# A change to a kernel

A Trainium2 kernel in raw Bass. Each change is traced through the code before it is run; then its result is given, and at the end why.

## The inputs

From the reference program:

~~~python
D_MODEL = 1024
BATCH = 1
SEQ = 256
DEPTH = 2
A_WIDTH = D_MODEL // 2
A_HEAD_DIM = 128
A_HEADS = A_WIDTH // A_HEAD_DIM
A_CHUNK = 64
B_WIDTH = D_MODEL - A_WIDTH
B_HEAD_DIM = 64
B_HEADS = B_WIDTH // B_HEAD_DIM
B_CONFIGS = ((128, 1), (512, 4), (2048, 16))
EVEN_IN = 5 * A_WIDTH + 3 * B_WIDTH
C_HEADS = 8
C_HEAD_DIM = D_MODEL // C_HEADS // 2
C_Q_BLOCK = 128
ODD_IN = 3 * D_MODEL
D_FF = 2816
N_EXPERTS = 8
TOP_K = 2
ROPE_THETA = 10000.0
LN_EPS = 1e-5
RMS_EPS = 1e-5
MASK_VALUE = -1e30
MIN_FORGET = 1e-30
DEEPNORM_ALPHA = (2 * DEPTH) ** 0.25
DEEPNORM_BETA = (8 * DEPTH) ** -0.25
N_EVEN = (DEPTH + 1) // 2
N_ODD = DEPTH // 2
F32 = jnp.float32
kernel_name = 'hybrid_hgrn2_dilated_diffattn_moe_encoder'
_drawn_inputs = setup_inputs
def setup_inputs(seed: int = 0) -> dict:
    key = jax.random.key(seed)
    keys = iter(jax.random.split(key, 32))
    D = D_MODEL
    beta = DEEPNORM_BETA
    def normal(shape, scale):
        return jax.random.normal(next(keys), shape, F32) * scale
    def gain(shape):
        return 1.0 + normal(shape, 0.02)
    even_cols = jnp.concatenate([jnp.ones((3 * A_WIDTH,), F32), jnp.full((A_WIDTH,), beta, F32),
                                 jnp.ones((A_WIDTH + 2 * B_WIDTH,), F32), jnp.full((B_WIDTH,), beta, F32)])
    odd_cols = jnp.concatenate([jnp.ones((2 * D,), F32), jnp.full((D,), beta, F32)])
    return {
        'x': normal((BATCH, SEQ, D), 1.0),
        'ev_w_in': normal((N_EVEN, D, EVEN_IN), D ** -0.5) * even_cols,
        'ev_lb_logits': normal((N_EVEN, A_WIDTH), 0.5),
        'ev_hgrn_norm': gain((N_EVEN, A_HEAD_DIM)),
        'ev_w_out': normal((N_EVEN, D, D), beta * D ** -0.5),
        'ev_ln1_g': gain((N_EVEN, D)),
        'ev_ln1_b': normal((N_EVEN, D), 0.02),
        'ev_w1': normal((N_EVEN, D, D_FF), beta * D ** -0.5),
        'ev_w3': normal((N_EVEN, D, D_FF), beta * D ** -0.5),
        'ev_w2': normal((N_EVEN, D_FF, D), beta * D_FF ** -0.5),
        'ev_ln2_g': gain((N_EVEN, D)),
        'ev_ln2_b': normal((N_EVEN, D), 0.02),
        'od_w_in': normal((N_ODD, D, ODD_IN), D ** -0.5) * odd_cols,
        'od_lambda': normal((N_ODD, 4, C_HEAD_DIM), 0.1),
        'od_subln': gain((N_ODD, 2 * C_HEAD_DIM)),
        'od_w_out': normal((N_ODD, D, D), beta * D ** -0.5),
        'od_ln1_g': gain((N_ODD, D)),
        'od_ln1_b': normal((N_ODD, D), 0.02),
        'od_router': normal((N_ODD, D, N_EXPERTS), D ** -0.5),
        'od_w1': normal((N_ODD, N_EXPERTS, D, D_FF), beta * D ** -0.5),
        'od_w3': normal((N_ODD, N_EXPERTS, D, D_FF), beta * D ** -0.5),
        'od_w2': normal((N_ODD, N_EXPERTS, D_FF, D), beta * D_FF ** -0.5),
        'od_ln2_g': gain((N_ODD, D)),
        'od_ln2_b': normal((N_ODD, D), 0.02),
    }
def setup_inputs(seed=0):
    import zlib
    import numpy as np
    out = dict(_drawn_inputs(seed))
    spreads = {}
    factors = {'ev_hgrn_norm': 8.0,
     'ev_ln2_g': 2.701,
     'od_lambda': 8.0,
     'od_subln': 37.427,
     'od_ln1_g': 7.564,
     'od_ln1_b': 16.445,
     'od_ln2_g': 22.649,
     'od_ln2_b': 23.264,
     'ev_ln2_b': 2.831}
    for name, (base, spread) in spreads.items():
        noise = np.random.default_rng([zlib.crc32(name.encode()), seed]).standard_normal(out[name].shape)
        drawn = base * np.exp(spread * noise) if base else spread * noise
        out[name] = __import__('jax').numpy.asarray(drawn.astype(out[name].dtype))
    for name, factor in factors.items():
        out[name] = (out[name] * factor).astype(out[name].dtype)
    return out
~~~

## The kernel

This version passes the check below. Parts that the changes do not touch are left out, as marked.

~~~python
import math
from contextlib import ExitStack
import numpy as np
import concourse.bass as bass
from concourse import mybir
ALU = mybir.AluOpType
ACT = mybir.ActivationFunctionType
AX_X = mybir.AxisListType.X
F32 = mybir.dt.float32
F32R = mybir.dt.float32r
U8 = mybir.dt.uint8
I32 = mybir.dt.int32
P = 128
S, D = 256, 1024
NT = S // P
# ... lines 16 to 21 left out
NE = 8
# ... lines 23 to 33 left out
NU = 352
UB = FF // NU
TILE = 1536
GT = 4
RAW = 2 * GT
G_SQ = [(2, NB)] * GT
G_UP = [(4, NU)] * GT
# ... lines 41 to 59 left out
def constants():
    pos = np.arange(S)
# ... lines 62 to 73 left out
    before = np.broadcast_to((e[None, :] < e[:, None]).astype(np.float32).reshape(1, -1), (P, NE * NE))
    return {
        "levels": np.concatenate([level_matrices(), level_masks()], 1),
        "band": np.ascontiguousarray(bias.reshape(NT, P, S).transpose(1, 0, 2)).reshape(P, -1),
# ... lines 78 to 81 left out
def trunk(nc, a, c, out):
    with ExitStack() as ctx:
        sem = lambda name: ctx.enter_context(nc.semaphore(name))
# ... lines 85 to 87 left out
        def at(name, shape, dt=F32, offset=None):
            size = int(np.prod(shape[1:])) * (1 if dt == U8 else 4)
            here = cur[0] if offset is None else offset
            if offset is None:
# ... lines 92 to 101 left out
        xT_hi = own("xT_hi", [P, KD, S], F32R)
        xT_lo = own("xT_lo", [P, KD, S], F32R)
        small = own("small", [P, 3, P])
        ident, earlier, slots = small[:, 0, :], small[:, 1, :], small[:, 2, :]
        rope = own("rope", [P, NT, 2, BD // 2])
        stat = own("stat", [P, NT, 2, 6])
        mv = own("mv", [P, NT, 2])
# ... lines 109 to 111 left out
        before = own("before", [P, NE, NE])
# ... lines 113 to 118 left out
        band, o = at("band", [P, NT, S], F32, o)
        ropeT, _ = at("ropeT", [P, 2, 512], F32, o)
# ... lines 121 to 126 left out
        qk2 = [at(f"qk2_{i}", [P, 2, 2, S], F32, oA + i * 4096)[0] for i in range(2)]
        hT, oC = at("hgT", [P, 3, AH, S], F32, oB)
        ATo, oD = at("ATo", [P, AH, 2, P], F32, oC)
        ATd = proj[:, :, ZB:ZB + 512].rearrange("p t (h c) -> p t h c", h=AH)
        qkT, q1 = at("qkT", [P, 8, S], F32, oB)
        zP = [at(f"zP{i}", [P, NT, S], F32, q1 + 2048 * i)[0] for i in range(2)]
        pT = [at(f"pT{i}", [P, NT, S], F32, q1 + 4096 + 2048 * i)[0] for i in range(2)]
        hnorm, oF = at("hnorm", [P, AD], F32, max(oD, q1 + 8192))
        zP.append(at("zP2", [P, NT, S], F32, oF)[0])
# ... lines 136 to 140 left out
        hT_hi, f2 = at("hT_hi", [P, KF, S], F32R, f1)
        hT_lo, f3 = at("hT_lo", [P, KF, S], F32R, f2)
# ... lines 143 to 148 left out
        qkT2, d2 = at("qkT2", [P, 16, S], F32, d1)
        eP = [at(f"eP{i}", [P, 2, NT, S], F32, d2 + 4096 * i)[0] for i in range(2)]
        aP = [at(f"aP{i}", [P, NT, S], F32, d2 + 8192 + 2048 * i)[0] for i in range(2)]
        aT = [at(f"aT{i}", [P, NT, S], F32, d2 + 12288 + 2048 * i)[0] for i in range(2)]
# ... lines 153 to 171 left out
        pick, m9 = at("pick", [P, NT, P], F32, m8)
        put, m11 = at("put", [P, S], F32R, m9)
        y_hi, m12 = at("y_hi", [P, D], F32R, m11)
        y_lo, m13 = at("y_lo", [P, D], F32R, m12)
        xT_f, m14 = at("xT_f", [P, KD, S], F32, m5)
        route, m16 = at("route", [P, 12, NT, NE], F32, m13)
        cmp, m17 = at("cmp", [P, 2, NT, NE, NE], F32, m16)
        ones, m19 = at("ones", [P, P], F32, m17)
        seat, m20 = at("seat", [P, NT, 2 * NE], F32, m19)
        gate_col, m21 = at("gate_col", [P, NT], F32, m20)
        slot_gate, m22 = at("slot_gate", [P, 1], F32, m21)
        more, m23 = at("more", [P, 1], I32, m22)
# ... lines 184 to 189 left out
        rows, _ = at("rows", [P, D], F32, m27)
# ... lines 191 to 193 left out
        psum = ctx.enter_context(nc.psum_tensor("psum", [P, 8, 512], F32))
        raw_full = [sem(f"raw_full{i}") for i in range(RAW)]
        late_full = sem("late_full")
        hi_done, lo_done, tile_used = sem("hi_done"), sem("lo_done"), sem("tile_used")
        const_in, small_in, band_in, lb_in = sem("const_in"), sem("small_in"), sem("band_in"), sem("lb_in")
        x_in = [sem(f"x_in{t}") for t in range(NT)]
        lev_in, vec_in, gain_in, rope_in = (sem(n) for n in ("lev_in", "vec_in", "gain_in", "rope_in"))
        dve_link, pool_link = sem("dve_link"), sem("pool_link")
        t_ps, t_hi, t_lo = sem("t_ps"), sem("t_hi"), sem("t_lo")
        in_act, in_dve = sem("in_act"), sem("in_dve")
        ln_mv, ln_rstd = sem("ln_mv"), sem("ln_rstd")
        ln_done0, ln_done1, mix_done = sem("ln_done0"), sem("ln_done1"), sem("mix_done")
        up_silu, up_h = sem("up_silu"), sem("up_h")
        ht_ps, ht_hi, ht_lo = sem("ht_ps"), sem("ht_hi"), sem("ht_lo")
        g_sig, g_k, g_f, g_ln, g_hi, g_lo, g_lev = (sem(n) for n in ("g_sig", "g_k", "g_f", "g_ln", "g_hi", "g_lo", "g_lev"))
        gate_c = sem("gate_c")
        lb_e, lb_d = sem("lb_e"), sem("lb_d")
        rope_done = sem("rope_done")
        bt_ps, bt_act, bt_dve = sem("bt_ps"), sem("bt_act"), sem("bt_dve")
        b_s, b_nm, b_p, b_n, b_tp, b_te, b_av = (sem(n) for n in ("b_s", "b_nm", "b_p", "b_n", "b_tp", "b_te", "b_av"))
        ht2_ps, ht2_act, ht2_dve = sem("ht2_ps"), sem("ht2_act"), sem("ht2_dve")
        e_ps, e_exp, e_qk, s_ps, s_ev, o_ps = (sem(n) for n in ("e_ps", "e_exp", "e_qk", "s_ps", "s_ev", "o_ps"))
        r_sq, r_ms, r_rs = (sem(n) for n in ("r_sq", "r_ms", "r_rs"))
        rope2_pool = sem("rope2_pool")
        h_ms, h_pw = sem("h_ms"), sem("h_pw")
        lam_x = sem("lam_x")
# ... lines 220 to 227 stand in the diff
            sem(n) for n in ("m_silu", "m_h", "m_tp", "m_thi", "m_tlo", "m_yhi", "m_ylo", "m_sc", "m_acc"))
        on_kept, heads_out = sem("on_kept"), sem("heads_out")
        ones_set, sub_in, lm_in, lam_s = sem("ones_set"), sem("sub_in"), sem("lm_in"), sem("lam_s")
        rows_done, out_sent = sem("rows_done"), sem("out_sent")
        def turned_at(i):
            return 4 * i if i < 2 else 4 * i - 2
        def moved_at(i):
            return 4 * i if i < 2 else 4 * i + 2
        def pair_rows(xT, p, odd):
            return xT[64 * odd:64 * odd + 64, 4 + p, :]
        def pair_bank(p, odd):
            return psum[64 * odd:64 * odd + 64, 6 + p % 2, S * odd:S * odd + S]
        def by_bank(xT, b):
            return xT[:, 4 * (b % 2):4 * (b % 2) + 4, (b // 2) * P:(b // 2 + 1) * P]
# ... lines 242 to 248 left out
        def split_hi(act, q, par, shapes, js=range(GT), first=False, in_late=False, after_late=False, into=whi, since=1):
            for j in js:
# ... lines 251 to 259 left out
        def split_lo(dve, q, par, shapes, js=range(GT), in_late=False, high=whi, into=wlo):
            for j in js:
                kc, n = shapes[j]
                dve.wait_ge(hi_done, 2 * GT * q + GT * par + j + 1)
                src = late[j] if in_late else raw[GT * par + j]
                nc.vector.tensor_tensor(into[j][:, 0:kc * n], src[:, 0:kc * n],
                                        high[j][:, 0:kc * n].bitcast(F32), ALU.subtract).then_inc(lo_done, 1)
# ... lines 267 to 289 left out
        def sq_src(w, b):
            return [w[:, 2 * j:2 * j + 2, bass.ds(b * NB, NB)] for j in range(GT)]
        def up_src(w1, w3, b):
            return [w[:, 4 * j:4 * j + 4, bass.ds(b * NU, NU)] for w in (w1, w3) for j in range(2)]
        def dn_src(w2, half, part):
            return [w2[:, k0:k0 + kc, half * NB:(half + 1) * NB] for k0, (kc, _) in zip(DN_K0[part], G_DN[part])]
# ... lines 296 to 298 left out
        def up_src_e(e, b):
            return [w[:, bass.ds(e, 1), 4 * j:4 * j + 4, bass.ds(b * NU, NU)].rearrange("p e k n -> p (e k) n")
                    for w in (m_w1, m_w3) for j in range(2)]
        def dn_src_e(e, half, part):
            return [m_w2[:, bass.ds(e, 1), k0:k0 + kc, half * NB:(half + 1) * NB].rearrange("p e k n -> p (e k) n")
                    for k0, (kc, _) in zip(DN_K0[part], G_DN[part])]
        TURNS = [(0, 4, 6, 3), (4, 4, 7, 4), (8, 4, 6, 5), (12, 4, 7, 6), (16, 3, 6, 7), (19, 3, 3, None)]
        TURN_AFTER = {after: g for g, (_, _, _, after) in enumerate(TURNS) if after is not None}
# ... lines 307 to 316 left out
        def q_moe(n):
            return Q_MOE + 6 * n
        def up_group(n, b):
            return q_moe(n) + b // 2, b % 2
        def up_shapes(b):
            return G_UP if b < UB else G_DN[0]
        block = ctx.enter_context(nc.Block())
        @block.sync
        def _(sp):
            sp.dma_start(ident, c["small"][:, 0:P]).then_inc(const_in, 16)
# ... lines 327 to 335 left out
            with sp.Fori(0, 4) as q:
                for par in range(2):
                    load_group(sp, Q_UP + q, par, G_UP, up_src(w_1, w_3, 2 * q + par))
# ... lines 339 to 346 left out
            def load_up(n, e, first):
                with sp.Fori(first, 4) as q:
                    for par in range(2):
                        load_group(sp, q_moe(n) + q, par, G_UP, up_src_e(e, 2 * q + par))
            def load_down(n, e, groups=4):
                for half, part in ((0, 0), (0, 1), (1, 0), (1, 1))[:groups]:
                    load_group(sp, q_moe(n) + 4 + half, part, G_DN[part], dn_src_e(e, half, part))
            for par in range(2):
                load_group(sp, Q_MOE, par, G_UP, up_src_e(0, par))
# ... lines 356 to 366 left out
            sp.wait_ge(more_set, 1)
            flag = sp.value_load(more[0:1, 0:1], min_val=0, max_val=1)
# ... lines 369 to 377 left out
        def _(pool):
            n_link = [0]
            def link(ins):
                n_link[0] += 1
                ins.then_inc(pool_link, 1)
                pool.wait_ge(pool_link, n_link[0])
# ... lines 384 to 389 left out
            def rsqrt(dst, src, scale):
                link(nc.gpsimd.tensor_scalar(dst, src, scale, EPS, ALU.mult, ALU.add))
                return nc.gpsimd.tensor_tensor(dst, dst, neg_half[:, 0:dst.shape[1]], ALU.pow)
            def ln_rsqrt(i):
                for t in range(NT):
                    pool.wait_ge(ln_mv, NT * i + t + 1)
                    rsqrt(ln_rs[:, t:t + 1], mv[:, t, 1:2], 1.0).then_inc(ln_rstd, 1)
            def rotate(src, t, tmp, done):
# ... lines 398 to 404 left out
                cos = rope[:, t, 0:1, :].broadcast_to([P, n, 32])
                sin = rope[:, t, 1:2, :].broadcast_to([P, n, 32])
                nc.gpsimd.tensor_tensor(A, both, cos, ALU.mult)
                link(nc.gpsimd.tensor_tensor(B, both, sin, ALU.mult))
                nc.gpsimd.tensor_tensor(half[:, :, 0, :], Ah[:, :, 0, :], Bh[:, :, 1, :], ALU.subtract).then_inc(done, 1)
                nc.gpsimd.tensor_tensor(half[:, :, 1, :], Ah[:, :, 1, :], Bh[:, :, 0, :], ALU.add).then_inc(done, 1)
# ... lines 411 to 423 left out
            for t in range(NT):
                link(nc.gpsimd.tensor_tensor(proj[:, t, GA:GA + 512], proj[:, t, GA:GA + 512],
                                             sga[:, t, :], ALU.mult))
                v = proj[:, t, GA:GA + 512].rearrange("p (h c) -> p h c", h=AH)
                nc.gpsimd.tensor_tensor(v, v, hnorm[:, None, :].broadcast_to([P, AH, AD]), ALU.mult).then_inc(gate_c, 1)
# ... lines 429 to 436 left out
            def rms_heads(r, on, gain, dst):
# ... lines 438 to 441 left out
                nc.gpsimd.tensor_tensor(dst.rearrange("p t (h c) -> p t h c", h=4), on, gain, ALU.mult).then_inc(heads_out, 1)
# ... lines 443 to 447 left out
            pool.dma_start(sent[P:NE * P, :].rearrange("(r p) d -> p r d", p=P),
                           rows[:, None, :].broadcast_to([P, NE - 1, D])).then_inc(zero_out, 16)
# ... lines 450 to 479 left out
            def load_rows(e):
                if e > 1:
                    pool.wait_ge(m_ga, 2 * e)
# ... lines 483 to 490 left out
            pool.wait_ge(m_ga, 2 * NE)
            for i in range(2 * NT):
                if i >= 2:
                    pool.wait_ge(back_used, i - 1)
                pool.indirect_dma_start(y_out[:] if i % 2 else rows[:], None, done_rows,
                                        bass.IndirectOffsetOnAxis(ap=row_from[:, i:i + 1], axis=0)).then_inc(back_in1 if i % 2 else back_in0, 16)
            ln_rsqrt(3)
        @block.scalar
        def _(act):
# ... lines 500 to 503 left out
            def keep_square(sq, on, ready, value):
                act.wait_ge(ready, value)
                nc.scalar.copy(on, psum[:, 6:8, :].rearrange("p t (h c) -> p t h c", h=4)).then_inc(on_kept, 1)
                act.wait_ge(on_kept, 1 if on is on0 else 2)
# ... lines 508 to 510 left out
            def in_block(q, par, dst, col, nxt, to_end=True):
                split_hi(act, *nxt, G_SQ, js=EARLY)
                act.wait_ge(tile_used, group_used(q, par))
                nc.scalar.copy(dst[:, 0, bass.ds(col, NB)], psum[:, 2 * par, :]).then_inc(in_act, 1)
# ... lines 515 to 678 left out
            nc.scalar.activation(route[:, 4], route[:, 3], ACT.Exp).then_inc(m_ex, 1)
            def gather_hi(n):
                for b in range(2):
                    act.wait_ge(m_ga, 2 * n + b + 1)
                    nc.scalar.copy(xe_hi[:, 4 * b:4 * b + 4, :].rearrange("p k s -> p (k s)"), psum[:, 4 + b, :]).then_inc(m_ga_hi, 1)
            def keep_map(n):
                act.wait_ge(m_gt, n - NE + 2)
                nc.scalar.copy(put[:], psum[:, 6, 2 * P:4 * P]).then_inc(m_put_r, 1)
                nc.scalar.copy(slot_gate[:], psum[:, 6, 0:1]).then_inc(m_put_r, 1)
            def turn_hi(n, g):
                k0, kc, bank, _ = TURNS[g]
                act.wait_ge(m_tp, 6 * n + g + 1)
                nc.scalar.copy(hTe_hi[:, k0:k0 + kc, :].rearrange("p k s -> p (k s)"), psum[:, bank, 0:kc * P]).then_inc(m_thi, 1)
            def block_e(n, b, again=False):
                split_hi(act, *up_group(n, b + 1), up_shapes(b + 1), js=EARLY, after_late=again)
                act.wait_ge(tile_used, group_used(*up_group(n, b)))
                act.wait_ge(m_h, 8 * n + b + 1)
                nc.scalar.activation(silu_e[:, b % 2, :], psum[:, 2 * (b % 2), 0:NU], ACT.Silu).then_inc(m_silu, 1)
                split_hi(act, *up_group(n, b + 1), up_shapes(b + 1), js=LATE, after_late=again)
            def expert(n, last, again=False):
# ... lines 699 to 710 left out
                for half in range(2):
# ... lines 712 to 717 left out
                    if last:
                        act.wait_ge(m_put_r, 2 * (n - NE + 2))
# ... lines 720 to 730 left out
            act.wait_ge(more_set, 1)
# ... lines 732 to 740 left out
        def _(dve):
            n_link = [0]
            def link(ins):
                n_link[0] += 1
                ins.then_inc(dve_link, 1)
                dve.wait_ge(dve_link, n_link[0])
# ... lines 747 to 755 left out
            def mean_var(t):
                nc.vector.bn_aggr(mv[:, t, :], stat[:, t, :, :].rearrange("p a b -> p (a b)")).then_inc(ln_mv, 1)
            def normalize(i, t):
# ... lines 759 to 763 left out
                nc.vector.scalar_tensor_tensor(v, v, ln_rs[:, t:t + 1], gains[:, 1, :], ALU.mult,
                                               ALU.add).then_inc(ln_done1 if t else ln_done0, 1)
# ... lines 766 to 788 left out
            def sum_squares(r, sq):
                dve.wait_ge(r_sq, r + 1)
                nc.vector.tensor_reduce(vec[:, 32:40].rearrange("p (t h) -> p t h", h=4), sq, AX_X, ALU.add).then_inc(r_ms, 1)
            transposed_lo(0)
            split_lo(dve, Q_IN, 0, G_SQ)
            def in_block(q, par, dst, col, nxt, to_end=True):
                split_lo(dve, *nxt, G_SQ, js=EARLY)
                dve.wait_ge(tile_used, group_used(q, par))
                nc.vector.tensor_copy(dst[:, 1, bass.ds(col, NB)], psum[:, 2 * par + 1, :]).then_inc(in_dve, 1)
# ... lines 798 to 821 left out
            nc.vector.tensor_tensor(sBv, sBv, one_lb, ALU.mult).then_inc(g_k, 1)
# ... lines 823 to 839 left out
            def scale_pair(n):
# ... lines 841 to 859 left out
                for out_, in_, e, f in ((Qn, q_, Ef, 1), (Qn, q_, Eb, 0), (Kn, kf, Ef, 0), (Kn, kb, Eb, 1)):
                    ins = nc.vector.tensor_tensor(out_[:, :, :, f, :], in_[:, :, :, f, :], e[:, :, :, f, :], ALU.mult)
                ins.then_inc(e_qk, 1)
            def keep_scores(n):
# ... lines 864 to 867 left out
                for h in range(2):
                    ins = nc.vector.copy_predicated(kept(n)[:, h, :, :], masks[:, level - 2:level - 1, :].broadcast_to([P, 2, P]), src[:, h, :, :])
# ... lines 870 to 881 left out
            def b_logits(h):
# ... lines 883 to 886 left out
                link(nc.vector.scalar_tensor_tensor(z[:].rearrange("p t s -> p (t s)"), psum[:, h % 4, :],
                                                    BD ** -0.5, band[:].rearrange("p t s -> p (t s)"), ALU.mult, ALU.add))
                link(nc.vector.tensor_reduce(vec[:, 2 * h:2 * h + 2], z[:], AX_X, ALU.max))
                nc.vector.tensor_scalar(vec[:, 16 + 2 * h:18 + 2 * h], vec[:, 2 * h:2 * h + 2], -1.0, None,
                                        ALU.mult).then_inc(b_nm, 1)
            def b_normal(h):
                dve.wait_ge(b_p, 2 * h + 2)
                link(nc.vector.reciprocal(vec[:, 64 + 2 * h:66 + 2 * h], vec[:, 48 + 2 * h:50 + 2 * h]))
                for t in range(NT):
                    z = zP[h % 3][:, t, :]
                    ins = nc.vector.tensor_scalar(z, z, vec[:, 64 + 2 * h + t:65 + 2 * h + t], None, ALU.mult)
# ... lines 898 to 919 left out
            split_lo(dve, Q_OUT, 1, G_SQ, js=(0,), high=ah0, into=al0)
            split_lo(dve, Q_OUT, 1, G_SQ, js=(1, 2, 3), high=ah0, into=al0)
            split_lo(dve, Q_UP, 0, G_UP, js=EARLY)
# ... lines 923 to 925 left out
            split_lo(dve, Q_UP, 0, G_UP, js=LATE)
            end_and_begin(0, Q_OUT, 2)
            def up_blocks(q, last=False):
                for par in range(2):
                    nxt = (Q_UP + q, 1, G_UP) if par == 0 else (Q_DN, 0, G_DN[0]) if last else (Q_UP + q + 1, 0, G_UP)
                    split_lo(dve, *nxt, js=EARLY)
                    b = 2 * q + par
                    dve.wait_ge(up_silu, b + 1)
                    nc.vector.tensor_tensor(h_nat[:, :, bass.ds(b * NU, NU)], silu[:],
                                            psum[:, 4 * par + 2:4 * par + 4, 0:NU], ALU.mult).then_inc(up_h, 1)
                    split_lo(dve, *nxt, js=LATE)
# ... lines 937 to 947 left out
            split_lo(dve, Q_DN, 1, G_DN[1])
            for g in range(6, 11):
                hidden_lo(g)
            split_lo(dve, Q_DN + 1, 0, G_DN[0])
# ... lines 952 to 956 left out
            split_lo(dve, Q_DN + 1, 1, G_DN[1], high=ah1, into=al1)
            split_lo(dve, Q_IN2, 0, G_SQ, js=EARLY)
# ... lines 959 to 964 left out
            link(nc.vector.tensor_tensor(lam4[:, :, 0, :], lam4[:, :, 0, :], lam4[:, :, 1, :], ALU.mult))
            nc.vector.tensor_reduce(vec[:, 88:90], lam4[:, :, 0, :], AX_X, ALU.add).then_inc(lam_s, 1)
            dve.wait_ge(sub_in, 16)
            link(nc.vector.tensor_scalar(sub[:], sub[:], 1.0 - LAMBDA_INIT, None, ALU.mult))
# ... lines 969 to 979 left out
            link(nc.vector.tensor_scalar(vec[:, 92:93], vec[:, 92:93], -LAMBDA_INIT, None, ALU.add))
            def map_max(h):
                p = h % 2
                dve.wait_ge(c_s, h + 1)
                link(nc.vector.tensor_reduce(vec[:, 4 * p:4 * p + 4],
                                             psum[:, 2 * p:2 * p + 2, :].rearrange("p m (t s) -> p (m t) s", t=2), AX_X, ALU.max))
                nc.vector.tensor_scalar(vec[:, 16 + 4 * p:20 + 4 * p], vec[:, 4 * p:4 * p + 4], -(CD ** -0.5), None,
                                        ALU.mult).then_inc(c_mx, 1)
            def combine(h):
# ... lines 989 to 992 left out
                link(nc.vector.reciprocal(rden[:, h, :], den[:, h, :]))
                link(nc.vector.scalar_tensor_tensor(cmap[:, h, :], rden[:, h, 2:4], vec[:, 92:93], den[:, h, 0:2], ALU.mult, ALU.mult))
                for t in range(NT):
                    ins = nc.vector.scalar_tensor_tensor(aP[p][:, t, :], eP[p][:, 1, t, :], cmap[:, h, t:t + 1],
                                                         eP[p][:, 0, t, :], ALU.mult, ALU.add)
                ins.then_inc(c_a, 1)
            def mean_squares(g):
                dve.wait_ge(r_sq, 2 + 2 * g)
                r0 = rden[:, 4 * g:4 * g + 4, 0:2].rearrange("p h t -> p t h")
                nc.vector.tensor_tensor(hrs[:, g], r0, r0, ALU.mult)
                link(nc.vector.tensor_reduce(hms[:, g], sq2, AX_X, ALU.add))
                nc.vector.tensor_tensor(hms[:, g], hms[:, g], hrs[:, g], ALU.mult).then_inc(h_ms, 1)
            def normal_heads(g):
                dve.wait_ge(h_pw, g + 1)
                r0 = rden[:, 4 * g:4 * g + 4, 0:2].rearrange("p h t -> p t h")
                link(nc.vector.tensor_tensor(hrs[:, g], hrs[:, g], r0, ALU.mult))
                for t in range(NT):
                    for h in range(4):
                        col = g * 512 + h * 128
                        values = psum[:, 6 + t, h * 128:h * 128 + 128] if g else on2[:, t, h, :]
                        ins = nc.vector.scalar_tensor_tensor(proj2[:, t, col:col + 128], values, hrs[:, g, t, h:h + 1], sub[:],
                                                             ALU.mult, ALU.mult)
# ... lines 1015 to 1023 left out
                combine(h)
                if h + 2 < CH:
                    map_max(h + 2)
                if h == 5:
                    mean_squares(0)
            normal_heads(0)
            mixed_lo(0)
            mean_squares(1)
            normal_heads(1)
            mixed_lo(1)
            split_lo(dve, Q_OUT2, 1, G_SQ)
            dve.wait_ge(tile_used, group_used(Q_OUT2, 0))
            for t in range(NT):
                residual(0, 0, t)
            end_of_stage(2, Q_OUT2, 2, (q_moe(0), 0, G_UP))
# ... lines 1039 to 1045 stand in the diff
            both = lambda i: cmp[:, i].rearrange("p t a b -> p (t a b)")
            other = route[:, LG, :, None, :].broadcast_to([P, NT, NE, NE])
            mine = route[:, LG, :, :, None].broadcast_to([P, NT, NE, NE])
            nc.vector.tensor_tensor(cmp[:, 0], other, mine, ALU.is_gt)
            link(nc.vector.tensor_tensor(cmp[:, 1], other, mine, ALU.is_equal))
            link(nc.vector.tensor_tensor(cmp[:, 1], cmp[:, 1], before[:, None, :, :].broadcast_to([P, NT, NE, NE]), ALU.mult))
            link(nc.vector.tensor_tensor(both(0), both(0), both(1), ALU.add))
            flat = lambda i: route[:, i].rearrange("p t e -> p (t e)")
            link(nc.vector.tensor_reduce(flat(GTR), cmp[:, 0].rearrange("p t a b -> p (t a) b"), AX_X, ALU.add))
            nc.vector.tensor_scalar(flat(SEL), flat(GTR), 2.0, None, ALU.is_lt).then_inc(m_sel, 1)
# ... lines 1056 to 1076 stand in the diff
                    dve.wait_ge(m_ga_hi, 2 * n + b + 1)
                    dst = slice(4 * b, 4 * b + 4)
                    nc.vector.tensor_tensor(xe_lo[:, dst, :].rearrange("p k s -> p (k s)"), psum[:, 4 + b, :],
                                            xe_hi[:, dst, :].rearrange("p k s -> p (k s)").bitcast(F32),
                                            ALU.subtract).then_inc(m_ga_lo, 1)
            def turn_lo(n, g):
                k0, kc, bank, _ = TURNS[g]
                dve.wait_ge(m_thi, 6 * n + g + 1)
                nc.vector.tensor_tensor(hTe_lo[:, k0:k0 + kc, :].rearrange("p k s -> p (k s)"), psum[:, bank, 0:kc * P],
                                        hTe_hi[:, k0:k0 + kc, :].rearrange("p k s -> p (k s)").bitcast(F32),
                                        ALU.subtract).then_inc(m_tlo, 1)
            def block_e(n, b):
                split_lo(dve, *up_group(n, b + 1), up_shapes(b + 1), js=EARLY)
                dve.wait_ge(m_silu, 8 * n + b + 1)
                nc.vector.tensor_tensor(h_e[:, b * NU:(b + 1) * NU], silu_e[:, b % 2, :], psum[:, 2 * (b % 2) + 1, 0:NU],
                                        ALU.mult).then_inc(m_h, 1)
                split_lo(dve, *up_group(n, b + 1), up_shapes(b + 1), js=LATE)
            def add_half(n, half):
                cols = slice(half * NB, (half + 1) * NB)
                dve.wait_ge(m_sc, 2 * (n - NE + 1) + half + 1)
                nc.vector.tensor_tensor(x[:, :, cols], x[:, :, cols], psum[:, 4 + 2 * half:6 + 2 * half, :],
                                        ALU.add).then_inc(m_acc, 1)
            def statistics(half):
                dve.wait_ge(m_acc, 2 + half)
                for t in range(NT):
                    nc.vector.bn_stats(stat[:, t, half, :], x[:, t, half * NB:(half + 1) * NB])
            def add_rows(i):
# ... lines 1104 to 1107 left out
                nc.vector.scalar_tensor_tensor(x[:, t, :], y_out[:] if i % 2 else rows[:], disp[:, 1, i:i + 1], x[:, t, :],
                                               ALU.mult, ALU.add).then_inc(back_used, 1)
            def expert(n, e, last, end=False):
                q0 = q_moe(n)
                if end:
                    pick_tokens(n, e)
# ... lines 1114 to 1119 left out
                if not last:
                    gather_lo(n + 1)
                turn_lo(n, 5)
                split_lo(dve, q0 + 4, 1, G_DN[1])
                split_lo(dve, q0 + 5, 0, G_DN[0])
                for half in range(2):
                    if half:
                        split_lo(dve, q0 + 5, 1, G_DN[1], in_late=end)
                        if last:
                            if end:
                                dve.wait_ge(back_used, 2 * NT)
                            add_half(n, 0)
                        if end:
                            statistics(0)
                        if not last:
                            split_lo(dve, q0 + 6, 0, G_UP)
                    if last:
                        cols = slice(half * NB, (half + 1) * NB)
                        dve.wait_ge(m_yhi, 2 * n + half + 1)
                        nc.vector.scalar_tensor_tensor(y_lo[:, cols], psum[:, 2 * half, :], slot_gate[:],
                                                       y_hi[:, cols].bitcast(F32), ALU.mult, ALU.subtract).then_inc(m_ylo, 1)
                if last:
# ... lines 1142 to 1148 stand in the diff
            link(nc.vector.tensor_tensor(flat(ROW), flat(ROW), flat(POS), ALU.add))
            link(nc.vector.tensor_tensor(route[:, ROW], route[:, ROW], route[:, EB, 0:1, :].broadcast_to([P, NT, NE]), ALU.add))
            def by_rank(plane, i):
                for r in range(2):
                    ins = nc.vector.scalar_tensor_tensor(flat(R0 + r), flat(GTR), float(r), flat(plane), ALU.is_equal, ALU.mult)
                link(ins)
                link(nc.vector.tensor_reduce(disp[:, i, :], route[:, R0:R0 + 2].rearrange("p r t e -> p (r t) e"), AX_X, ALU.add))
            by_rank(ROW, 0)
# ... lines 1157 to 1168 stand in the diff
            with dve.Fori(0, NE - 1) as n:
                expert(n, n, False)
            expert(NE - 1, NE - 1, True, end=True)
            statistics(1)
            flag = dve.value_load(more[0:1, 0:1], min_val=0, max_val=1)
            with dve.If(flag):
                with dve.Fori(0, NE) as e:
                    split_lo(dve, q_moe(e + NE), 0, G_UP)
                    dve.wait_ge(m_gt, e + 1)
                    pick_tokens(e + NE, e)
                    gather_lo(e + NE)
                    block_e(e + NE, 0)
                    expert(e + NE, e, True)
                dve.wait_ge(m_acc, 2 * NE + 3)
                for t in range(NT):
                    for half in range(2):
                        nc.vector.bn_stats(stat[:, t, half, :], x[:, t, half * NB:(half + 1) * NB])
# ... lines 1186 to 1191 left out
        def _(pe):
            def transpose_chunks(src, ts=range(NT), norm=None, mixed=None):
                for t in ts:
                    if mixed is not None:
                        pe.wait_ge(mix_done, mixed + t + 1)
                    if norm is not None:
                        pe.wait_ge(ln_done1 if t else ln_done0, norm + 1)
                    for kb in range(2):
                        for kk in range(4):
                            ins = nc.tensor.transpose(psum[:, 4 + 2 * t + kb, kk * P:(kk + 1) * P], src(4 * kb + kk, t), ident)
                        ins.then_inc(t_ps, 1)
            def last_group(q, shapes, k0s, lhs, bank, last_k, high=whi, low=wlo):
                hi, lo = lhs
                for t in range(NT):
                    for j, (kc, n) in enumerate(shapes):
                        if t == 0:
                            pe.wait_ge(lo_done, 2 * GT * q + GT + j + 1)
                        for kk in range(kc):
# ... lines 1210 to 1212 left out
                            ps = psum[:, bank + t, :]
# ... lines 1214 to 1241 left out
            def square_block(q, par, bank, turned=None):
                for j in range(GT):
                    if turned is not None and 2 * j in (0, 4):
                        pe.wait_ge(t_lo, turned - 1 + j // 2)
                    tile_products(pe, q, par, j, 2, NB, 2 * j, (xT_hi, xT_lo),
                                  [(psum[:, bank + t, :], t * P) for t in range(NT)], 0, KD - 1)
# ... lines 1248 to 1253 left out
            def queries_keys_hgrn(i):
                for hp in range(2):
                    if i == 2:
                        pe.wait_ge(ht2_dve if hp else ht2_act, 1)
                    for hh in range(2):
                        for t in range(NT):
                            h = 2 * hp + hh
                            src = proj[:, t, h * AD:(h + 1) * AD] if i == 0 else sB[:, t, (i - 1) * 512 + h * AD:(i - 1) * 512 + (h + 1) * AD]
                            ins = nc.tensor.transpose(psum[:, 4 + 2 * i % 4 + hp, hh * S + t * P:hh * S + t * P + P], src, ident)
# ... lines 1263 to 1277 left out
            def exponents(u):
# ... lines 1279 to 1283 left out
                for t in range(NT):
                    if u == 0:
                        pe.wait_ge(g_lo, t + 1)
                    for hh in range(2):
                        h = 2 * pair + hh
                        for d in range(2):
                            dst = psum[:, 2 * hh + t, d * S:(d + 1) * S]
# ... lines 1291 to 1295 left out
            def scores(n):
# ... lines 1297 to 1304 left out
                for hh in range(2):
                    h = 2 * pair + hh
                    for i in range(2):
                        dst = psum[:, 4 + n % 2, hh * S + i * P:hh * S + i * P + P]
# ... lines 1309 to 1324 left out
            for b in range(4):
                for kk in range(2):
                    for t in range(NT):
                        col = QB + (2 * b + kk) * P
                        ins = nc.tensor.transpose(psum[:, b, kk * S + t * P:kk * S + t * P + P], proj[:, t, col:col + P], ident)
# ... lines 1330 to 1338 left out
            def b_scores(h):
# ... lines 1340 to 1345 left out
                for t in range(NT):
                    ins = nc.tensor.matmul(psum[:, h % 4, t * S:(t + 1) * S], qkT[rows, h // 2, t * P:(t + 1) * P],
                                           qkT[rows, 4 + h // 2, :], start=True, stop=True)
                ins.then_inc(b_s, 1)
            def turn(src, h, done):
                for sc in range(NT):
                    for t in range(NT):
                        ins = nc.tensor.transpose(psum[:, 4 + h % 2, sc * S + t * P:sc * S + t * P + P],
                                                  src[:, t, sc * P:(sc + 1) * P], ident)
# ... lines 1355 to 1360 left out
            def b_values(h):
# ... lines 1362 to 1367 left out
                for sc in range(NT):
                    ins = nc.tensor.matmul(psum[:, 6 + h // 2 % 2, S * (h % 2):S * (h % 2) + S], proj[:, sc, pair:pair + P],
# ... lines 1370 to 1373 left out
            for h in range(BH):
# ... lines 1375 to 1377 left out
                if h == BH - 1:
                    pe.wait_ge(heads_out, 1)
                    for t in range(NT):
                        for k in range(4):
                            ins = nc.tensor.transpose(psum[:, 2 + t, k * P:(k + 1) * P], proj[:, t, k * P:(k + 1) * P], ident)
# ... lines 1383 to 1405 left out
            def turn_hidden(upto):
                while n_turned[0] < min(upto, KF // 2):
# ... lines 1408 to 1411 left out
                    for kk in range(2):
                        for t in range(NT):
                            k = 2 * g + kk
                            ins = nc.tensor.transpose(psum[:, g % 4, kk * S + t * P:kk * S + t * P + P],
                                                      h_nat[:, t, k * P:(k + 1) * P], ident)
# ... lines 1417 to 1432 left out
            def queries_keys(half):
                for b in range(4):
                    if half:
                        pe.wait_ge(bt_dve if b % 2 else bt_act, 3 + b // 2)
                    for kk in range(2):
                        for t in range(NT):
                            col = half * D + (2 * b + kk) * P
                            ins = nc.tensor.transpose(psum[:, 4 + b, kk * S + t * P:kk * S + t * P + P], proj2[:, t, col:col + P], ident)
# ... lines 1441 to 1452 left out
            def map_scores(h):
# ... lines 1454 to 1457 left out
                for t in range(NT):
                    for m in range(2):
                        rows = slice(CD * m, CD * m + CD)
                        ins = nc.tensor.matmul(psum[:, 2 * (h % 2) + m, t * S:(t + 1) * S], qkT2[rows, h, t * P:(t + 1) * P],
# ... lines 1462 to 1485 left out
            map_values(CH - 1)
            def turn_heads(g):
                for t in range(NT):
                    pe.wait_ge(mix_done, 2 * g + t + 1)
                    for kk in range(4):
                        k = 4 * g + kk
                        ins = nc.tensor.transpose(psum[:, 4 + 2 * g + t, kk * P:(kk + 1) * P], proj2[:, t, k * P:(k + 1) * P], ident)
                    ins.then_inc(t_ps, 1)
            turn_heads(0)
            for j in range(GT):
                if j in (0, 2):
                    pe.wait_ge(t_lo, moved_at(4) + j + 2)
                tile_products(pe, Q_OUT2, 0, j, 2, NB, 2 * j, (xT_hi, xT_lo),
                              [(psum[:, t, :], t * P) for t in range(NT)], 0, KD - 1)
# ... lines 1500 to 1525 stand in the diff
                    for t in range(NT):
                        ins = nc.tensor.matmul(psum[:, 4 + k // 4, (k % 4) * P:(k % 4 + 1) * P],
                                               xn[:, t, k * P:(k + 1) * P], pick[:, t, :], start=(t == 0), stop=(t == NT - 1))
                    if k % 4 == 3:
                        ins.then_inc(m_ga, 1)
            def turn_rows(n):
                pe.wait_ge(rows_in, 16 * n)
                for k in range(KD):
                    ins = nc.tensor.transpose(psum[:, 4 + k // 4, (k % 4) * P:(k % 4 + 1) * P], rows[:, k * P:(k + 1) * P], ident)
                    if k % 4 == 3:
                        ins.then_inc(m_ga, 1)
            def place(picks):
                pe.wait_ge(m_pick, picks)
                for t in range(NT):
                    ins = nc.tensor.transpose(psum[:, 6, 2 * P + t * P:3 * P + t * P], pick[:, t, :], ident)
                for t in range(NT):
                    ins = nc.tensor.matmul(psum[:, 6, 0:1], pick[:, t, :], gate_col[:, t:t + 1],
                                           start=(t == 0), stop=(t == NT - 1))
                ins.then_inc(m_gt, 1)
            def turn_hidden_e(n, g):
                k0, kc, bank, _ = TURNS[g]
                for k in range(kc):
                    ins = nc.tensor.transpose(psum[:, bank, k * P:(k + 1) * P], h_e[:, (k0 + k) * P:(k0 + k + 1) * P], ident)
                ins.then_inc(m_tp, 1)
            def scatter(n, half):
                pe.wait_ge(m_ylo, 2 * (n - NE + 1) + half + 1)
                for t in range(NT):
                    dst = psum[:, 4 + 2 * half + t, :]
                    cols = slice(half * NB, (half + 1) * NB)
                    nc.tensor.matmul(dst, put[:, t * P:(t + 1) * P], y_hi[:, cols], start=True, stop=False)
                    ins = nc.tensor.matmul(dst, put[:, t * P:(t + 1) * P], y_lo[:, cols], start=False, stop=True)
                ins.then_inc(m_sc, 1)
# ... lines 1558 to 1568 stand in the diff
                for b in range(1, UB):
                    block_e(n, b)
                    if b == GATHER_AFTER:
                        if not last:
                            turn_rows(n + 1)
                        elif end:
                            place(2)
                    if b in TURN_AFTER:
                        g = TURN_AFTER[b]
                        pe.wait_ge(m_h, 8 * n + b + 2)
                        if g == 0 and last:
                            pe.wait_ge(m_put_r, 2 * (n - NE + 2))
                        if g >= 2:
                            pe.wait_ge(m_tlo, 6 * n + g - 1)
                        turn_hidden_e(n, g)
                for half in range(2):
                    for part in range(2):
# ... lines 1586 to 1588 left out
                        for j, (kc, w) in enumerate(G_DN[part]):
                            k0 = DN_K0[part][j]
                            if not half:
                                done = [g for g, (c0, _, _, _) in enumerate(TURNS) if c0 < k0 + kc]
# ... lines 1593 to 1595 left out
                            if not half and not part and j == 0:
                                pe.wait_ge(m_h, 8 * n + 10)
# ... lines 1598 to 1606 left out
            pe.wait_ge(more_set, 1)
# ... lines 1608 to 1611 left out
            flag = pe.value_load(more[0:1, 0:1], min_val=0, max_val=1)
            with pe.If(flag):
                with pe.Fori(NE, 2 * NE) as n:
                    pe.wait_ge(m_acc, 2 * n - 2 * NE + 3)
# ... lines 1616 to 1622 left out
def kernel(**inputs):
# ... lines 1624 to 1626 left out
    arrays, ins, consts = {}, {}, {}
# ... lines 1628 to 1630 left out
        ins[name] = nc.dram_tensor(f"in_{name}", v.shape, mybir.dt.from_np(v.dtype), kind="ExternalInput").ap()
# ... lines 1632 to 1634 left out
    out = nc.dram_tensor("out", (1, S, D), F32, kind="ExternalOutput").ap()
    trunk(nc, ins, consts, out)
    return run(nc, [arrays], core_ids=[0]).results[0]["out"]
~~~

## The check

Each version is built for the chip and then run in the instruction-level simulator with its race detector on. The run must end, and the outputs must be finite and agree with the reference within bounds. A version can fail by a data race, a semaphore race, a deadlock, NaN or inf, wrong values, a read of memory that it has not written, or a refusal by the build. The simulator fills memory that was never written with NaN and refuses most reads of bytes that still belong to an earlier tile.

## Change 1, to the kernel above

~~~diff
--- before.py
+++ after.py
@@ -220,8 +220,8 @@
         c_s, c_mx, c_e, c_a, c_tp, c_te, c_av = (sem(n) for n in ("c_s", "c_mx", "c_e", "c_a", "c_tp", "c_te", "c_av"))
         rt_in, bf_in, rx_act, rx_dve, m_lg, m_sel, m_ex, m_d, m_pos, more_set, xn_set = (
             sem(n) for n in ("rt_in", "bf_in", "rx_act", "rx_dve", "m_lg", "m_sel", "m_ex", "m_d", "m_pos", "more_set", "xn_set"))
-        m_pick, m_ga, m_ga_hi, m_ga_lo, m_put_r, m_gt = (
-            sem(n) for n in ("m_pick", "m_ga", "m_ga_hi", "m_ga_lo", "m_put_r", "m_gt"))
+        m_pick, m_ga, m_ga_hi, m_ga_lo, m_put_r, m_gt, m_tot = (
+            sem(n) for n in ("m_pick", "m_ga", "m_ga_hi", "m_ga_lo", "m_put_r", "m_gt", "m_tot"))
         zero_set, zero_out, m_idx, sent_out = (sem(n) for n in ("zero_set", "zero_out", "m_idx", "sent_out"))
         rows_in, y_sent, back_in0, back_in1, back_used = (sem(n) for n in ("rows_in", "y_sent", "back_in0", "back_in1", "back_used"))
         m_silu, m_h, m_tp, m_thi, m_tlo, m_yhi, m_ylo, m_sc, m_acc = (
@@ -1039,7 +1039,7 @@
             LG, GTR, TOP, DIF, EXS, SEL, GATE, POS = range(8)
             dve.wait_ge(t_ps, turned_at(6))
             nc.vector.tensor_copy(by_bank(xT_f, 3), psum[:, 7, :].rearrange("p (k s) -> p k s", s=P)).then_inc(rx_dve, 1)
-            split_lo(dve, q_moe(0), 0, G_UP, js=(1, 2, 3))
+            split_lo(dve, q_moe(0), 0, G_UP, js=(1,))
             dve.wait_ge(m_lg, 1)
             link(nc.vector.tensor_copy(route[:, LG], psum[:, 0, 0:NT * NE].rearrange("p (t e) -> p t e", e=NE)))
             dve.wait_ge(bf_in, 16)
@@ -1056,21 +1056,19 @@
             link(nc.vector.tensor_reduce(route[:, TOP, :, 0], route[:, LG], AX_X, ALU.max))
             nc.vector.tensor_tensor(route[:, DIF], route[:, LG], route[:, TOP, :, 0:1].broadcast_to([P, NT, NE]),
                                     ALU.subtract).then_inc(m_d, 1)
-            dve.wait_ge(m_ex, 1)
-            dve.wait_ge(m_sel, 1)
-            link(nc.vector.tensor_tensor(route[:, EXS], route[:, EXS], route[:, SEL], ALU.mult))
-            link(nc.vector.tensor_reduce(route[:, TOP, :, 1], route[:, EXS], AX_X, ALU.add))
-            link(nc.vector.reciprocal(route[:, TOP, :, 2], route[:, TOP, :, 1]))
-            link(nc.vector.tensor_tensor(route[:, GATE], route[:, EXS], route[:, TOP, :, 2:3].broadcast_to([P, NT, NE]), ALU.mult))
             dve.wait_ge(small_in, 16)
             dve.wait_ge(m_pos, 1)
             link(nc.vector.tensor_scalar(flat(POS), psum[:, 1, 0:NT * NE], 1.0, None, ALU.add))
             link(nc.vector.tensor_tensor(flat(POS), flat(POS), flat(SEL), ALU.mult))
-            for r in range(2):
+            def seats(r):
                 link(nc.vector.tensor_scalar(seat[:, :, r * NE:(r + 1) * NE], route[:, POS], -1.0 - r * P, None, ALU.add))
+            seats(0)
             def pick_tokens(n, e):
                 for t in range(NT):
-                    nc.vector.tensor_scalar(pick[:, t, :], slots, seat[:, t, bass.ds(n, 1)], None, ALU.is_equal)
+                    ins = nc.vector.tensor_scalar(pick[:, t, :], slots, seat[:, t, bass.ds(n, 1)], None, ALU.is_equal)
+                if e is None:
+                    ins.then_inc(m_pick, 1)
+                    return
                 nc.vector.tensor_copy(gate_col[:], route[:, GATE, :, bass.ds(e, 1)].rearrange("p t e -> p (t e)")).then_inc(m_pick, 1)
             def gather_lo(n):
                 for b in range(2):
@@ -1142,7 +1140,23 @@
                     add_half(n, 1)
                 else:
                     block_e(n + 1, 0)
-            pick_tokens(0, 0)
+            pick_tokens(0, None)
+            dve.wait_ge(m_tot, 1)
+            link(nc.vector.tensor_reduce(route[:, TOP, 0, 3:4], psum[:, 2, 0:NE], AX_X, ALU.max))
+            nc.vector.tensor_scalar(more[:], route[:, TOP, 0, 3:4], float(P), None, ALU.is_gt).then_inc(more_set, 1)
+            nc.vector.memset(mv[:, 0, :], 0.0).then_inc(m_h, 1)
+            nc.vector.memset(mv[:, 1, :], 0.0).then_inc(m_h, 1)
+            nc.vector.memset(stat[:], 0.0).then_inc(m_acc, 1)
+            split_lo(dve, q_moe(0), 0, G_UP, js=(2,))
+            gather_lo(0)
+            split_lo(dve, q_moe(0), 0, G_UP, js=(3,))
+            seats(1)
+            dve.wait_ge(m_ex, 1)
+            dve.wait_ge(m_sel, 1)
+            link(nc.vector.tensor_tensor(route[:, EXS], route[:, EXS], route[:, SEL], ALU.mult))
+            link(nc.vector.tensor_reduce(route[:, TOP, :, 1], route[:, EXS], AX_X, ALU.add))
+            link(nc.vector.reciprocal(route[:, TOP, :, 2], route[:, TOP, :, 1]))
+            link(nc.vector.tensor_tensor(route[:, GATE], route[:, EXS], route[:, TOP, :, 2:3].broadcast_to([P, NT, NE]), ALU.mult))
             ROW, R0, EB = 8, 9, 11
             nc.vector.tensor_scalar(route[:, EB, 0, :], slots[:, 0:NE], float(P), -1.0, ALU.mult, ALU.add)
             link(nc.vector.tensor_scalar(flat(ROW), flat(POS), float(P), float((NE - 1) * P), ALU.is_gt, ALU.mult))
@@ -1157,12 +1171,6 @@
             nc.vector.tensor_scalar(row_from[:], disp[:, 0, :], float(ZERO_ROW), None, ALU.min)
             nc.vector.tensor_copy(row_to[:], disp[:, 0, :]).then_inc(m_idx, 1)
             by_rank(GATE, 1)
-            link(nc.vector.tensor_reduce(route[:, TOP, 0, 3:4], psum[:, 2, 0:NE], AX_X, ALU.max))
-            nc.vector.tensor_scalar(more[:], route[:, TOP, 0, 3:4], float(P), None, ALU.is_gt).then_inc(more_set, 1)
-            gather_lo(0)
-            nc.vector.memset(mv[:, 0, :], 0.0).then_inc(m_h, 1)
-            nc.vector.memset(mv[:, 1, :], 0.0).then_inc(m_h, 1)
-            nc.vector.memset(stat[:], 0.0).then_inc(m_acc, 1)
             dve.wait_ge(xn_set, 1)
             link(nc.vector.tensor_scalar(x[:], x[:], ALPHA, None, ALU.mult))
             block_e(0, 0)
@@ -1500,26 +1508,33 @@
                 if j == 0:
                     turn_heads(1)
             last_group(Q_OUT2, G_SQ, [2 * j for j in range(GT)], (xT_hi, xT_lo), 2, KD - 1)
+            def keep_busy(n, bank):
+                for _ in range(n):
+                    nc.tensor.matmul(psum[:, bank, 0:S], ident, x[:, 0, 0:S], start=True, stop=True)
             pe.wait_ge(rt_in, 16)
             for t in range(NT):
                 transpose_chunks(x_chunk, ts=(t,), norm=2)
+                keep_busy(2, 2 + t)
                 pe.wait_ge(rx_act, 2 + t)
                 if t:
                     pe.wait_ge(rx_dve, 1)
                 for k in range(KD):
                     ins = nc.tensor.matmul(psum[:, 0, t * NE:(t + 1) * NE], xT_f[:, k, t * P:(t + 1) * P], router[:, k, :],
                                            start=(k == 0), stop=(k == KD - 1))
-            ins.then_inc(m_lg, 1)
+                if t:
+                    ins.then_inc(m_lg, 1)
+                keep_busy(4, 2 + t)
             SEL = 5
             pe.wait_ge(m_sel, 1)
             pe.wait_ge(small_in, 16)
             pe.wait_ge(ones_set, 1)
             nc.tensor.matmul(psum[:, 1, 0:NE], earlier, route[:, SEL, 0, :], start=True, stop=True)
             nc.tensor.matmul(psum[:, 1, NE:2 * NE], ones[:], route[:, SEL, 0, :], start=True, stop=False)
-            nc.tensor.matmul(psum[:, 1, NE:2 * NE], earlier, route[:, SEL, 1, :], start=False, stop=True)
+            nc.tensor.matmul(psum[:, 1, NE:2 * NE], earlier, route[:, SEL, 1, :], start=False, stop=True).then_inc(m_pos, 1)
             for t in range(NT):
                 ins = nc.tensor.matmul(psum[:, 2, 0:NE], ones[:], route[:, SEL, t, :], start=(t == 0), stop=(t == NT - 1))
-            ins.then_inc(m_pos, 1)
+            ins.then_inc(m_tot, 1)
+            keep_busy(2, 3)
             def gather(picks):
                 pe.wait_ge(m_pick, picks)
                 for k in range(KD):
@@ -1558,11 +1573,12 @@
             def block_e(n, b):
                 pe.wait_ge(m_h, 8 * n + b + 1)
                 for j in range(GT):
+                    if b == 0 and j < 2:
+                        pe.wait_ge(m_ga_hi, 2 * n + j + 1)
+                        pe.wait_ge(m_ga_lo, 2 * n + j + 1)
                     tile_products(pe, *up_group(n, b), j, 4, NU, 4 * (j % 2), (xe_hi, xe_lo),
                                   [(psum[:, 2 * (b % 2) + j // 2, 0:NU], 0)], 0, KD - 1)
             def first_block(n):
-                pe.wait_ge(m_ga_hi, 2 * n + 2)
-                pe.wait_ge(m_ga_lo, 2 * n + 2)
                 block_e(n, 0)
             def expert(n, last, end=False):
                 q0 = q_moe(n)
~~~

### Trace

1. Hunks in order.
 - Names: new semaphore `m_tot`.
 - DVE router part: `split_lo(..., js=(1,2,3))` becomes `js=(1,)`, so `wlo[2]`, `wlo[3]` and `lo_done` come later.
 - DVE gates: the `m_ex`/`m_sel` waits and the EXS, TOP and GATE operations leave. `seats(r)` is a function and only `seats(0)` runs. `pick_tokens(n, None)` skips `gate_col` and increments `m_pick` on the second pick.
 - DVE after the definitions: `pick_tokens(0, None)`, wait `m_tot`, `more`, memsets of `mv` and `stat` with `m_h` and `m_acc`, split 2, `gather_lo(0)`, split 3, `seats(1)`, then the gates.
 - DVE later: the old `more`, gather and memset block is removed.
 - PE router: `keep_busy` writes banks 2 and 3 from `ident` and `x[:, 0, 0:256]`; `m_lg` is incremented inside the loop; `m_pos` moves to the last bank 1 matmul; `m_tot` goes on the bank 2 totals.
 - PE `block_e`: the `m_ga_hi`/`m_ga_lo` waits become per tile for j = 0, 1.

2. `keep_busy` operands. Stationary `ident` is [128,128] F32, moving `x` is [128,256] F32 in SBUF, and the output is 256 fp32 columns, 1 KiB of one 2 KiB bank. Legal. Each matmul has `start=True, stop=True`, and no one reads the result.

3. Is bank 2 still being read when `keep_busy(2, 2)` writes it? `last_group(..., 2, KD - 1)` put output in `psum[:, bank + t, :]`, banks 2 and 3, and DVE consumes them in `end_of_stage(2, Q_OUT2, 2, ...)`. For t = 0 the PE has passed `pe.wait_ge(ln_done0, 3)`, raised by the normalisation of x tile 0, which needs that tile's residual and so its bank 2 read. For t = 1 it has passed `ln_done1 >= 3`, so bank 3 is consumed. During t = 0 only bank 2 is written, so DVE may still read bank 3. The body of `residual` is left out; the bank-by-t reading follows from `residual(0, 0, t)` and the output layout.

4. Does `keep_busy` clash with the router reads? Router logits are in bank 0, the copies of `xT_f` come from banks 4 to 7 (DVE from `psum[:, 7, :]`). Busy banks are 2 and 3. After `m_lg`, DVE reads bank 0 while the PE writes bank 3. No shared bank.

5. Is `x[:, 0, 0:256]` stable while the PE reads it? The next printed writer is `link(nc.vector.tensor_scalar(x[:], x[:], ALPHA, ...))`. It used to follow transposes only; now the last reader is `keep_busy(2, 3)`, after `m_tot`. DVE passes `gather_lo(0)` first, whose `dve.wait_ge(m_ga_hi, ...)` depends on ACT's wait on `m_ga`, incremented by gather matmuls issued after `keep_busy(2, 3)`. The Trainium skill's TensorE page says matmuls start and end in program order. So all busy reads are over before x is scaled. DVE's work on tile 1 during t = 0 touches `x[:, 1]`, not the bytes read.

6. Split of `m_pos` and `m_tot`. `m_pos` = 1 after the third bank 1 matmul; DVE then reads `psum[:, 1, 0:16]` while the PE writes bank 2. Different banks. The reduce of `psum[:, 2, 0:NE]` follows `dve.wait_ge(m_tot, 1)`, and after that increment the PE writes bank 3 and, in gather, 4 and 5. The totals overwrite bank 2's columns 0 to 7 with `start=True` at t = 0, so busy leftovers are not added.

7. Waits that left with the gates: `m_ex` and `m_sel`. POS is now multiplied by SEL with no direct `m_sel` wait. `m_pos` comes from matmuls after `pe.wait_ge(m_sel, 1)`, so it carries SEL's completion. The first EXS read still follows `dve.wait_ge(m_ex, 1)`.

8. Could the PE's gather have leaned on `m_ex` for `xn`? `gather` waits only on `m_pick` and reads `xn`. Formerly `m_pick` followed `m_ex`, hence ACT's Exp. The writer of `xn` and the lines before the gather call are left out. DVE itself still has `dve.wait_ge(xn_set, 1)` after having passed `m_ex`, which suggests that `m_ex` was not the guard for `xn`; but no printed line settles the PE's own wait. This stays a risk, not a finding.

9. `pick_tokens(0, None)`: column 0 of `seat` is written by the linked `seats(0)` (columns 0 to 7). Picks t = 0, 1 are issued, and `m_pick` = 1 rides on the second, on DVE's strict FIFO queue, in the same form as the earlier picks ahead of the `gate_col` copy. Is `gate_col` missed? Its readers are in `place`; the first is `place(2)`, which waits for `m_pick >= 2`, raised in `expert(NE - 1, ..., end=True)` by `pick_tokens(7, 7)`, which does copy GATE. By then GATE is linked. Columns 8 to 15 come from `seats(1)`, before any n >= 8. POS is not changed between.

10. Early `m_h` and `m_acc`. After the memsets `m_h` = 2. PE block 0 waits for 1 and writes banks 0 and 1; the logits copy and the POS read are linked earlier. Block 1 waits for 2 and writes banks 2 and 3; the bank 2 reduce is linked before the memsets. Later counts (8n + b + 1) are unchanged. `mv` was read by Pool for stage 2, but `ln_rstd` gated the normalisation, which is over. `stat` in the printed lines is DVE's own. `m_acc` = 1 is below `statistics`' 2. `more` is written once, earlier; its readers wait for `more_set`, and the DVE's own load comes after seven experts.

11. Deadlock by the moved splits? `lo_done` still rises j = 0, 1, 2, 3. Split 2 needs `hi_done` for j = 2; ACT's high parts need no low part of the same group. Gather needs `m_pick`, already raised. `gather_lo(0)` needs ACT's `gather_hi(0)`. Split 3 comes before `block_e(0, 0)` on DVE. The PE takes j = 0 and 1, then 2, then 3, each supplied before DVE waits for a SiLU of block 0. SP's reload of that raw slot is only later. The ACT call order is left out, but the former first block waited for both gather halves before any tile, so ACT could not have needed block 0's `tile_used` before gathering. No cycle appears.

12. Per-tile gather waits. j = 0 reads chunks 0..3 (`4 * (j % 2)` = 0), written by b = 0 under `m_ga_hi/m_ga_lo >= 2n + 1`. j = 1 reads 4..7, needing 2n + 2. j = 2 and 3 reread these. Middle trip n = 3: 7, then 8; last n = 15: 31, then 32. Matches. ACT and DVE reading bank 5 beside PE writes to bank 0 is allowed. For n + 1, reuse of bank 0 after the down product is still gated by the new tile's `lo_done`; DVE's printed `gather_lo(n + 1)` precedes the down splits, so the old wait was not that guard.

13. PE gather writes banks 4 and 5 after passing `rx_act >= 3` and `rx_dve >= 1`, so the copies out of 4 to 7 are done. `pick` may share bytes with `xT_f`; its write follows `m_pos`, after all router reads.

14. Weighing: every printed count and bank closes. The riskiest new accesses are the `keep_busy` reads of x, closed by `m_ga` through `gather_lo(0)` ahead of the ALPHA scaling, and the earlier gather's unseen guard on `xn`. The forecast is a pass, with the latter as the remaining risk of a data race.

Verdict before the run: it passes the check (chance of passing: 80 in 100).

### Result

The version passed the check. It also gave the right result on a Trainium2 chip.

## Why change 1 passed

A near version failed with a data race:

~~~text
PsumBankConflict: PSUM bank conflict (core 0): DVE READ(psum) and the earlier PE WRITE(psum) both use PSUM bank 3, partitions 0-31, and nothing orders them: the earlier instruction is PE instruction #2478 and engine DVE is only synchronized with PE instructions through #2468.
Prior Instruction I-7267 :  PE Matmult out=[dt.float32@psum_set+1536:[[4096, 128], [1, 256]]] in=[dt.float32@x_65_set:[[2048, 128], [1, 256]], dt.float32@small_68_set:[[384, 128], [1, 128]]] start_tensor_calc=True stop_tensor_calc=True tile_size=(128, 128) tile_position=(0, 0) 
[cut]
~~~

From that version to this one:

~~~diff
--- before.py
+++ after.py
@@ -1509,11 +1509,11 @@
                     turn_heads(1)
             last_group(Q_OUT2, G_SQ, [2 * j for j in range(GT)], (xT_hi, xT_lo), 2, KD - 1)
-            def keep_busy(n):
+            def keep_busy(n, bank):
                 for _ in range(n):
-                    nc.tensor.matmul(psum[:, 3, 0:S], ident, x[:, 0, 0:S], start=True, stop=True)
+                    nc.tensor.matmul(psum[:, bank, 0:S], ident, x[:, 0, 0:S], start=True, stop=True)
             pe.wait_ge(rt_in, 16)
             for t in range(NT):
                 transpose_chunks(x_chunk, ts=(t,), norm=2)
-                keep_busy(2)
+                keep_busy(2, 2 + t)
                 pe.wait_ge(rx_act, 2 + t)
                 if t:
@@ -1524,5 +1524,5 @@
                 if t:
                     ins.then_inc(m_lg, 1)
-                keep_busy(4)
+                keep_busy(4, 2 + t)
             SEL = 5
             pe.wait_ge(m_sel, 1)
@@ -1535,5 +1535,5 @@
                 ins = nc.tensor.matmul(psum[:, 2, 0:NE], ones[:], route[:, SEL, t, :], start=(t == 0), stop=(t == NT - 1))
             ins.then_inc(m_tot, 1)
-            keep_busy(2)
+            keep_busy(2, 3)
             def gather(picks):
                 pe.wait_ge(m_pick, picks)
~~~

The easiest place to break is the `t = 0` trip of `keep_busy`. `last_group(Q_OUT2, ..., 2, KD - 1)` leaves its output in `psum[:, bank + t, :]`, banks 2 and 3, and DVE reads them in `end_of_stage(2, Q_OUT2, 2, ...)`. On that trip the PE has passed only `pe.wait_ge(ln_done1 if t else ln_done0, norm + 1)`, that is `ln_done0 >= 3`, so only tile 0's bank, 2, is known to be consumed. `keep_busy(2, 2 + t)` and `keep_busy(4, 2 + t)` write exactly that bank. Bank 3 is first written on trip 1, after `ln_done1 >= 3`.

The near version wrote `psum[:, 3, 0:S]` on both trips. Its message names a PE write at `psum_set+1536`, that is 3 × 512, with `x` and `small` as operands, against a DVE read of bank 3. The DVE read is likely tile 1's residual; the message prints no read instruction. PE #2478 belongs to the burst of 2.

The deciding rule is in the message and in the Trainium skill's PSUM page: two engines may not use one bank and 32-partition quadrant at once, so a wait must order them. The near version on a chip: not run.

The trace in hindsight. The forecast was right. Step 3 decided it: it ties bank 2 to `ln_done0` and bank 3 to `ln_done1`, and says "During t = 0 only bank 2 is written", which is the near version's fault.

Step 10 is false in "comes after seven experts": DVE's `value_load` follows the loop of seven and `expert(NE - 1, NE - 1, True, end=True)`, so eight.

Step 12 is false in "precedes the down splits": DVE's `block_e(n, 7)` splits the first down group (`up_shapes(8)` is `G_DN[0]`), and since the rest of DVE's `expert` after `gather_lo(n + 1)` is printed without that call, it stands before it. Only the later down splits follow `gather_lo(n + 1)`.

Steps 3 and 5 lean on the unprinted body of `residual` and on left-out lines of the normalisation. Steps 8 and 11 rest on left-out lines too: the guard on `xn` and the ACT call order. The pass settles the `xn` and deadlock doubts for this version. Step 14 names other accesses as riskiest, although bank 3 was the nearer one.

To carry over. When filler matmuls are put between per-tile waits, match the PSUM bank that each trip writes to the wait already passed on that trip: a wait for tile 0's normalisation frees tile 0's bank, not tile 1's.
